# A change to a kernel

A Trainium2 kernel in Tile for eight cores. Each change is traced through the code before it is run; then its result is given, and at the end why.

## The inputs

From the reference program:

~~~python
D_MODEL = 1024
BATCH = 1
SEQ = 256
DEPTH = 2
GRID_W = 64
CTX_LEN = 256
QBLOCK = 128
ROPE_THETA = 10000.0
NORM_EPS = 1e-6
N_MOD = 6
MIX_WIDTH = D_MODEL
HEAD_DIM = 64
GQA_HEADS = 8
GQA_KV_HEADS = 2
GQA_GROUP = GQA_HEADS // GQA_KV_HEADS
GQA_WIDTH = GQA_HEADS * HEAD_DIM
DIFF_HEADS = 4
DIFF_QK_DIM = HEAD_DIM // 2
DIFF_V_DIM = HEAD_DIM
DIFF_WIDTH = DIFF_HEADS * DIFF_V_DIM
MLA_HEADS = 4
MLA_Q_RANK = 192
MLA_KV_RANK = 128
MLA_NOPE_DIM = 64
MLA_ROPE_DIM = 32
MLA_V_DIM = 64
MLA_WIDTH = MLA_HEADS * MLA_V_DIM
IN_SPLITS = (GQA_HEADS * HEAD_DIM, GQA_KV_HEADS * HEAD_DIM, GQA_KV_HEADS * HEAD_DIM,
             DIFF_HEADS * 2 * DIFF_QK_DIM, DIFF_HEADS * 2 * DIFF_QK_DIM, DIFF_HEADS * DIFF_V_DIM,
             MLA_Q_RANK, MLA_KV_RANK, MLA_ROPE_DIM)
IN_WIDTH = sum(IN_SPLITS)
D_FF_DENSE = 2816
N_EXPERTS = 8
TOP_K = 2
D_FF_EXPERT = 1792
kernel_name = "hybrid_diffusion_prefix_block"
~~~

The reference program's inputs, by name, type and shape, before any split over the cores:

~~~text
x: bfloat16 [1, 256, 1024]
c: bfloat16 [1, 1024]
ctx: bfloat16 [1, 256, 1024]
c_ctx: bfloat16 [1024]
w_mod: bfloat16 [2, 1024, 6144]
b_mod: bfloat16 [2, 6144]
g_attn: bfloat16 [2, 1024]
g_ffn: bfloat16 [2, 1024]
w_in: bfloat16 [2, 1024, 1888]
w_out: bfloat16 [2, 1024, 1024]
gqa_gq: bfloat16 [2, 64]
gqa_gk: bfloat16 [2, 64]
diff_lq1: bfloat16 [2, 32]
diff_lk1: bfloat16 [2, 32]
diff_lq2: bfloat16 [2, 32]
diff_lk2: bfloat16 [2, 32]
diff_gsub: bfloat16 [2, 64]
mla_gcq: bfloat16 [2, 192]
mla_gckv: bfloat16 [2, 128]
mla_wuq: bfloat16 [2, 192, 384]
mla_wukv: bfloat16 [2, 128, 512]
ffn_w_in: bfloat16 [1, 1024, 5632]
ffn_w_out: bfloat16 [1, 2816, 1024]
moe_router: bfloat16 [1, 1024, 8]
moe_w_in: bfloat16 [1, 8, 1024, 3584]
moe_w_out: bfloat16 [1, 8, 1792, 1024]
g_final: bfloat16 [1024]
~~~

## The kernel

This version passes the check below. Parts that the changes do not touch are left out, as marked.

~~~python
import ml_dtypes
import math
import numpy as np
import concourse.bass as bass
from concourse import mybir
F32 = mybir.dt.float32
F16 = mybir.dt.float16
B16 = mybir.dt.bfloat16
ALU = mybir.AluOpType
ACTF = mybir.ActivationFunctionType
AX = mybir.AxisListType
GROUPS = [list(range(8))]
# ... lines 13 to 44 left out
def _rope_tabs():
# ... lines 46 to 49 left out
    for n, dim in enumerate((64, 32)):
# ... lines 51 to 57 left out
        for R in range(8):
            sl = slice(R * 32, R * 32 + 32)
# ... lines 60 to 62 left out
def kernel(tc, ins, outs):
    nc = tc.nc
    V, A, G, T, S = nc.vector, nc.scalar, nc.gpsimd, nc.tensor, nc.sync
# ... lines 66 to 78 left out
    pidv = V.partition_id()
    SWAP = [i ^ 1 for i in range(32)]
    st = ExitStack()
    with st:
        cp = st.enter_context(tc.sbuf_pool(name="cp", bufs=1))
        wp = st.enter_context(tc.sbuf_pool(name="wp", bufs=1))
        ap_ = st.enter_context(tc.sbuf_pool(name="act", bufs=1))
        a2 = st.enter_context(tc.sbuf_pool(name="act2", bufs=2))
        pp = st.enter_context(tc.psum_pool(name="pp", bufs=2))
        def ps(tag):
            return pp.tile([128, 512], F32, name="p" + tag, tag=tag)
        def ps16(tag):
            return pp.tile([128, 1024], F16, name="q" + tag, tag=tag)
# ... lines 92 to 103 left out
        S.dma_start(out=cvec[:, 0:1], in_=ins["c"][:, :].rearrange("o p -> p o"))
        A.dma_start(out=cvec[:, 1:2], in_=ins["c_ctx"][:].unsqueeze(1))
        wmod = {0: wp.tile([128, 6144], B16, name="wmod", tag="wmod")}
        S.dma_start(out=wmod[0][:, 0:1024], in_=ins["w_mod"][0, :, 0:1024])
        A.dma_start(out=wmod[0][:, 1024:2048], in_=ins["w_mod"][0, :, 1024:2048])
        xin = cp.tile([64, 1024], B16, name="xin")
        S.dma_start(out=xin[0:32, :], in_=ins["x"][0, :, :])
        A.dma_start(out=xin[32:64, :], in_=ins["ctx"][0, :, :])
        cst = cp.tile([128, NC], B16, name="cst")
        S.dma_start(out=cst[:], in_=cdram[:, :])
        bst = cp.tile([112, 128], B16, name="bst")
        S.dma_start(out=bst[0:96, :], in_=ins["b_mod"][:, :].rearrange("l (t p) -> (l t) p", p=128))
        S.dma_start(out=bst[96:112, :], in_=ins["g_attn"][:, :].rearrange("l (t p) -> (l t) p", p=128))
        rope = cp.tile([128, 4, 32], F32, name="rope")
        S.dma_start(out=rope[:], in_=rdram[bass.ds(pid, 1), :, :].rearrange("o p (a b) -> (o p) a b", a=4))
        gst = cp.tile([12, 128], B16, name="gst")
        V.memset(gst[:], 0.0)
        G.dma_start(out=gst[0:2, :], in_=ins["mla_gcq"][:, 0:128])
        G.dma_start(out=gst[2:4, :], in_=ins["mla_gckv"][:, :])
        G.dma_start(out=gst[4:6, 0:64], in_=ins["mla_gcq"][:, 128:192])
        for i, k in enumerate(("gqa_gq", "gqa_gk", "diff_gsub")):
            G.dma_start(out=gst[6 + 2 * i:8 + 2 * i, :].rearrange("l (h d) -> l h d", h=2), in_=ins[k][:, :].unsqueeze(1).to_broadcast([2, 2, 64]))
        win = {}
        def load_win(l, gate=None):
            w = wp.tile([128, 8, 1888], B16, name="win", tag="win")
            src = ins["w_in"][l].rearrange("(k p) c -> p k c", p=128)
# ... lines 130 to 152 left out
        blk = cp.tile([128, 128], F32, name="blk")
# ... lines 154 to 156 left out
        o128 = cp.tile([128, 128], F32, name="o128")
# ... lines 158 to 166 left out
        def rsqrt(o, i):
            A.activation(o, i, ACTF.Ln, bias=epsc[:])
            A.activation(o, o, ACTF.Exp, scale=-0.5)
        mods = {l: cp.tile([128, 48, 2], F32, name="mods%d" % l) for l in (0, 1)}
        bgT = cp.tile([128, 112], F32, name="bgT")
        def mod_send(l, t0, t1):
            n = t1 - t0
            p = ps("pa")
            for t in range(t0, t1):
                T.matmul(p[:, (t - t0) * 4:(t - t0) * 4 + 4], lhsT=wmod[l][:, t * 128:(t + 1) * 128], rhs=scv[:].rearrange("p a b -> p (a b)"), start=True, stop=True)
            snd = ap_.tile([128, n, 2], F32, name="msnd", tag="msnd%d" % n)
            return snd, V.tensor_reduce(snd[:], p[:, 0:n * 4].rearrange("p (a v h) -> p a v h", v=2, h=2), AX.X, ALU.add)
# ... lines 179 to 183 left out
        def gather_all(*pairs):
            outs_ = []
            for src, tag in pairs:
                outs_.append(a2.tile([128, 8] + list(src.shape[1:]), src.dtype, name="ag_" + tag, tag=tag))
            with tc.collective(replica_groups=GROUPS, shared_outs=[o[:] for o in outs_], sems=len(outs_)) as cc:
                inc = [cc.remote_dma_broadcast_einops(o[:], p[0][:], remote_sem=s, repeat="R p a b -> S p R a b") for o, p, s in zip(outs_, pairs, cc.sems)]
                for o, i, s in zip(outs_, inc, cc.sems):
                    cc.wait_inc(s, i, acquire=[o[:]])
            return outs_
        def rms_scaled(n0, n):
            sq = a2.tile([128, 8, n], B16, name="sq", tag="ha" if n == 64 else "sq")
            A.activation(sq[:], xr[:, :, n0:n0 + n], ACTF.Square)
            p = ps("po")
# ... lines 197 to 205 left out
        def fill(p, n):
            for i in range(n):
                T.matmul(p[:, 0:448], lhsT=oneb[:], rhs=cst[:, 0:448], start=True, stop=True)
        def gain_scale(l, which, v):
            n = v.stop - v.start
            sc, g = (8, bgT[:, 96 + l * 8:104 + l * 8]) if which == "attn" else (32, gT[:, 12 + l * 8:20 + l * 8])
            t = cp.tile([128, 8, n], F32, name="gs%s%d%d" % (which, l, v.start))
            V.scalar_tensor_tensor(t[:], mods[l][:, sc:sc + 8, v], 1.0, g.unsqueeze(2).to_broadcast([128, 8, n]), ALU.add, ALU.mult)
            return t
        def rope_apply(t, P, n, tab, E=None):
            E = E or V
            sh = a2.tile([128, 4, 32], F32, name="rsh", tag="rsh", bufs=3)
            V.stream_shuffle(sh[0:P, 0:n, :], t, SWAP)
            c = rope[0:P, 2 * tab].unsqueeze(1).to_broadcast([P, n, 32])
            s = rope[0:P, 2 * tab + 1].unsqueeze(1).to_broadcast([P, n, 32])
# ... lines 221 to 315 stand in the diff
                pC, sqc = e["pC"], e["sqc"]
# ... lines 317 to 325 stand in the diff
                        cqf = ap_.tile([128, n], F32, name="cqf%d" % j, tag="cqf%d" % j)
                        V.scalar_tensor_tensor(cqf[0:P], pC[0:P, j * n:(j + 1) * n], g, rsc[0:P], ALU.mult, ALU.mult)
                        A.copy(cqh[0:P, j, 0], cqf[0:P])
                        V.tensor_tensor(cqh[0:P, j, 1], cqf[0:P], cqh[0:P, j, 0], ALU.subtract)
                    else:
                        V.scalar_tensor_tensor(cqh[0:P, j, 0], pC[0:P, j * n:(j + 1) * n], g, rsc[0:P], ALU.mult, ALU.mult)
            def qG():
                p = e["pD"] = ps("pt")
# ... lines 334 to 340 stand in the diff
                t = e["wkT"] = wp.tile([128, 2, 128], B16, name="wkT", tag="wkT")
                for hd in range(4):
                    T.transpose(p[(hd % 2) * 64:(hd % 2) * 64 + 64, (hd // 2) * 128:(hd // 2) * 128 + 128], wukv[:, hd * 128:hd * 128 + 64], identb)
                V.tensor_copy(t[:].rearrange("p a b -> p (a b)"), p[:, 0:256])
            def qU():
                cqh = e["cqh"]
                pu, pr = ps("pa"), ps("pa")
                for t in range(2):
                    for j, P in ((0, 128), (1, 64)):
                        for x in range(terms):
                            for b in range(2):
                                T.matmul(pu[b * 64:b * 64 + 64, t * n:(t + 1) * n],
                                         lhsT=wuq[0:P, j, (2 * t + b) * 96:(2 * t + b) * 96 + 64],
                                         rhs=cqh[0:P, j, x], start=(j == 0 and x == 0), stop=(j == 1 and x == terms - 1))
                for hd in range(4):
                    for j, P in ((0, 128), (1, 64)):
# ... lines 357 to 372 stand in the diff
                    for t in range(2):
                        for x in range(terms):
                            T.matmul(pq[:, t * n:(t + 1) * n], lhsT=e["wkT"][sl, t, :], rhs=e["qnh"][sl, t, x], start=(x == 0), stop=(x == terms - 1))
                    pq_ = pq[:, 0:2 * n].rearrange("p (t v b) -> p t v b", t=2, v=nv)
                    hi = qab[:, 0].rearrange("p v (t a) b -> p a t v b", a=2)[:, par]
                    A.copy(hi, pq_)
                    if terms == 2:
# ... lines 380 to 417 stand in the diff
            V.tensor_copy(cf[:], cvec[:])
            th = cp.tile([128, 2], F32, name="cth")
            A.activation(th[:], cf[:], ACTF.Exp, scale=-1.0)
            sf = cp.tile([128, 2], F32, name="csf")
            V.tensor_scalar(th[:], th[:], 1e30, 1.0, ALU.min, ALU.add)
            V.reciprocal(th[:], th[:])
            V.tensor_tensor(sf[:], cf[:], th[:], ALU.mult)
            scv = cp.tile([128, 2, 2], F16, name="scv")
            V.tensor_copy(scv[:, :, 0], sf[:])
            V.tensor_tensor(scv[:, :, 1], sf[:], scv[:, :, 0], ALU.subtract)
            identb, trib = C("ident"), C("tri")
            idh = cp.tile([128, 128], F16, name="idh")
            V.tensor_copy(idh[:], C("ident"))
# ... lines 431 to 444 left out
            gst2 = cp.tile([24, 128], B16, name="gst2")
            G.dma_start(out=gst2[0:16, :], in_=ins["g_ffn"][:, :].rearrange("l (t p) -> (l t) p", p=128))
            G.dma_start(out=gst2[16:24, :], in_=ins["g_final"][:].rearrange("(t p) -> t p", p=128))
# ... lines 448 to 450 left out
            pb = pp.tile([128, 1024], B16, name="pbT", tag="po")
            T.transpose(pb[:, 0:112], bst[:], identb[0:112, 0:112])
            V.tensor_copy(bgT[:], pb[:, 0:112])
            xr = cp.tile([128, 8, 64], F32, name="xr")
            px = pp.tile([128, 1024], B16, name="pxT", tag="po")
            for k in range(8):
                T.transpose(px[:, k * 64:(k + 1) * 64], xin[:, k * 128:(k + 1) * 128], identb[0:64, 0:64])
            V.tensor_copy(xr[:].rearrange("p a b -> p (a b)"), px[:, 0:512])
            rst0 = rms_scaled(0, 64)
            mod_sum(0, 0, 16, gather_all((m0["snd"], "yr"))[0])
# ... lines 461 to 473 stand in the diff
            gT = cp.tile([128, 36], F32, name="gT")
            V.tensor_copy(gT[:, 0:12], pg[:, 0:12])
            V.tensor_scalar(gT[:, 0:2], gT[:, 0:2], 96 ** -0.5, None, ALU.mult)
            V.tensor_scalar(gT[:, 4:6], gT[:, 4:6], 96 ** -0.5, None, ALU.mult)
            V.tensor_scalar(gT[:, 6:8], gT[:, 6:8], 0.125, None, ALU.mult)
            gcol = {}
            for l in range(2):
                li = 0.8 - 0.6 * math.exp(-0.3 * l)
                V.tensor_scalar(gT[:, 10 + l:11 + l], gT[:, 10 + l:11 + l], 1.0 - li, None, ALU.mult)
                for i, k in enumerate(("cqa", "ckv", "cqb", "q", "k", "sub")):
                    gcol[k + str(l)] = gT[:, 2 * i + l:2 * i + l + 1]
# ... lines 485 to 487 left out
            for i in range(2):
                V.tensor_tensor(lp[:, i], lamst[:, 2 * i], lamst[:, 2 * i + 1], ALU.mult)
            ls = cp.tile([128, 2, 2], F32, name="lams")
            V.tensor_reduce(ls[:], lp[:], AX.X, ALU.add)
            A.activation(ls[:], ls[:], ACTF.Exp)
            for l in range(2):
# ... lines 494 to 503 stand in the diff
            nk = N // 128
            oT = a2.tile([128, 8, 32], F16, name="oT", tag="oT")
# ... lines 506 to 512 stand in the diff
                def fS():
# ... lines 514 to 533 stand in the diff
                        first(i)
                    pe = e["pe"] = a2.tile([128, 512], F16, name="pe", tag="pe", bufs=3)
                    sm = e["sm"] = a2.tile([128, 1], F32, name="sm", tag="sm", bufs=4)
                    A.activation(pe[:, 0:N], sc[:, 0:N], ACTF.Exp, bias=nm[:], accum_out=sm[:])
                def fR():
                    rc = a2.tile([128, 1], F32, name="rc", tag="rc", bufs=4)
                    V.reciprocal(rc[:], e["sm"][:])
                    dg = e["dg"] = a2.tile([128, 128], F16, name="dg", tag="dg", bufs=3)
                    if u[0] == "d":
                        V.tensor_scalar(dg[:, 0:64], patdh[:], rc[:], sgn[:, l:l + 1], ALU.mult, ALU.mult)
                    else:
                        V.tensor_scalar(dg[:], idh[:], rc[:], None, ALU.mult)
                def fT():
                    pt = ps("pt")
                    for kt in range(nk):
                        b0 = (kt // 2) * 256
                        T.matmul(pt[:, kt * M:(kt + 1) * M], lhsT=e["pe"][:, b0 + kt % 2:b0 + 256:2], rhs=e["dg"][:, 0:M], start=True, stop=True)
                    ptb = e["ptb"] = a2.tile([128, 512], F16, name="ptb", tag="ptb")
                    A.copy(ptb[:, 0:nk * M], pt[:, 0:nk * M])
# ... lines 553 to 565 stand in the diff
                        for kt in range(nk):
                            T.matmul(po[:, 0:128], lhsT=vt(kt)[:, 384:512], rhs=ptb[:, kt * 128:(kt + 1) * 128], start=(kt == 0), stop=(kt == nk - 1))
                        oc = e["oc"] = a2.tile([128, 128], F16, name="oc", tag="oc")
                        V.tensor_copy(oc[:], po[:, 0:128])
                    else:
                        t = int(u[1])
                        if t == 0:
                            acc["d"] = ps("po")
                        for hh in range(2):
                            h = 2 * t + hh
                            for kt in range(nk):
                                T.matmul(acc["d"][hh * 64:hh * 64 + 64, t * 32:t * 32 + 32], lhsT=vt(kt)[:, 128 + h * 64:192 + h * 64],
                                         rhs=ptb[:, kt * 64 + hh * 32:kt * 64 + hh * 32 + 32], start=(kt == 0), stop=(kt == nk - 1))
                        if t == 1:
                            sq = e["sq"] = a2.tile([128, 64], F32, name="sqd", tag="sqd")
# ... lines 581 to 583 left out
                def fF():
                    if u == "m":
                        po = ps("pa")
# ... lines 587 to 591 left out
                        pss = ps("pa")
# ... lines 593 to 598 left out
        def pipeline(us, after=None):
            for i in range(len(us) + 4):
                for d, k in enumerate("SRTOF"):
                    if 0 <= i - d < len(us):
                        us[i - d][k]()
                if after and i in after:
                    after[i]()
        def residual(l, chunk, v, p):
            sl = slice(v * 32, v * 32 + 32)
            t = a2.tile([128, 8, 32], F32, name="rt", tag="rt")
            V.tensor_tensor(t[:], p, mods[l][:, chunk * 8:chunk * 8 + 8, v].unsqueeze(2).to_broadcast([128, 8, 32]), ALU.mult)
            V.tensor_tensor(xr[:, :, sl], xr[:, :, sl], t[:], ALU.add)
        def out_proj(l, v, oT, nfill=0):
            w = wout[l]
            p = ps("pa")
# ... lines 614 to 618 left out
        def a2a(ysend):
            yr = a2.tile([128, 8, 256], F16, name="yr", tag="yr")
            with tc.collective(replica_groups=GROUPS, shared_outs=[yr[:]], sems=1) as cc:
                inc = cc.remote_dma_broadcast_einops(yr[:], ysend[:], remote_sem=cc.sems[0], rearrange="R p S f -> S p R f")
                cc.wait_inc(cc.sems[0], inc, acquire=[yr[:]])
            return yr
        def sum8(yr, nfill=0):
            p = ps("pt")
            fill(p, nfill)
            for R in range(8):
                T.matmul(p[:, 0:256], lhsT=idh[:], rhs=yr[:, R], start=(R == 0), stop=(R == 7))
            return p[:, 0:256].rearrange("p (a b) -> p a b", a=8)
        def modulated(o, xh, l, sh, g, v):
            V.tensor_tensor(xh, xh, g.unsqueeze(2).to_broadcast([128, 8, 32]), ALU.mult)
            V.tensor_tensor(o, xh, mods[l][:, sh:sh + 8, v].unsqueeze(2).to_broadcast([128, 8, 32]), ALU.add)
        def ffn_norm(l, v):
            xh = rms_scaled(v * 32, 32)
            h2 = a2.tile([128, 8, 32], F16, name="h2", tag="h2")
            modulated(h2[:], xh[:], l, 24, gffn[l, v][:, :, 0], v)
            return h2
        def glu(g, u, o, M, n):
            tt = a2.tile([128, 256], F32, name="glt", tag="glt", bufs=3)
            t = tt[0:M, 0:n]
            A.activation(t, g, ACTF.Exp, scale=-1.0)
            V.tensor_scalar(t, t, 1e30, 1.0, ALU.min, ALU.add)
            A.activation(t, t, ACTF.Ln)
            A.activation(t, t, ACTF.Exp, scale=-1.0)
            V.tensor_tensor(t, g, t, ALU.mult)
# ... lines 647 to 653 stand in the diff
                    T.matmul(p[0:M, gu * 256:(gu + 1) * 256], lhsT=wf1[:, k, gu * 352 + m * 128:gu * 352 + m * 128 + M],
                             rhs=ha[:, :, k, :], start=(k == 0), stop=(k == 7))
            glu(p[0:M, 0:256], p[0:M, 256:512], ac[0:M, m], M, 256)
        def ffn_down(ac):
            ysend = a2.tile([128, 8, 8, 32], F16, name="ysend", tag="ysend")
            py = [ps("pa"), ps("pa"), ps("po"), ps("po")]
# ... lines 660 to 670 left out
        def load_ffn_and_later(gate):
# ... lines 672 to 680 left out
            wmod[1] = wp.tile([128, 6144], B16, name="wmod", tag="wmod")
# ... lines 682 to 687 left out
            wm1a = wp.tile([128, 8, 2, 896], B16, name="wm1a")
            for k in range(8):
                wdma(wm1a[:, k], srcw1[:, k, :, 0:896])
            wrt = cp.tile([128, 8, 8], B16, name="wrt")
            wdma(wrt[:], ins["moe_router"][0].rearrange("(k p) e -> p k e", p=128))
        wf1 = wf2 = wm1a = wrt = srcw1 = srcw2 = None
# ... lines 694 to 707 stand in the diff
                (ha[0],) = gather_all((ffn_norm(0, 0), "ha"))
            def mods0():
# ... lines 710 to 716 stand in the diff
            ac0 = a2.tile([128, 3, 256], F16, name="ac", tag="ac")
            for m in range(3):
                ffn_up(ha[0], m, ac0, 2 if m == 0 else 0)
            yr0 = a2a(ffn_down(ac0))
            ac1 = a2.tile([128, 3, 256], F16, name="ac", tag="ac")
            for m in range(2):
                ffn_up(ha[1], m, ac1)
            mod_sum(1, 0, 48, rcv1)
            g1 = gain_scale(1, "attn", slice(0, 2))
            gffn[1, 0] = gain_scale(1, "ffn", slice(0, 1))
            residual(0, 5, 0, sum8(yr0))
            ffn_up(ha[1], 2, ac1)
            xh = rms_scaled(0, 32)
            h1 = ap_.tile([128, 8, 1, 64], F16, name="h1", tag="h1")
# ... lines 731 to 747 stand in the diff
        for a, b in ((0, 256), (256, 512), (512, 896)):
            for g in range(2):
                wdma(wm1b[:, :, g, a:b], srcw1[:, :, g, 896 + a:896 + b], g1b[0])
        wm2 = {}
        k = 0
        for name, n in (("wmod", 6), ("wf1", 5), ("wf2", 3)):
            t = wp.tile([128, n, 1024], B16, name=name, tag=name)
            for j in range(0, n, 2):
                e = min(n, j + 2)
                wdma(t[:, j:e], srcw2[:, k + j:k + e, :])
            for j in range(n):
                wm2[k + j] = t[:, j]
            k += n
        h2 = ffn_norm(1, 0)
# ... lines 762 to 769 stand in the diff
        lg = ap_.tile([32, 8], F32, name="lg")
        V.tensor_copy(lg[:], plg[0:32, 0:8])
        top = ap_.tile([32, 8], F32, name="top")
        V.max(top[:], lg[:])
        nm1 = ap_.tile([32, 1], F32, name="nm1")
        V.tensor_scalar(nm1[:], top[:, 0:1], -1.0, None, ALU.mult)
        ex = ap_.tile([32, 8], F32, name="ex")
        A.activation(ex[:], lg[:], ACTF.Exp, bias=nm1[:])
        em = ap_.tile([32, 8], F32, name="em")
        V.scalar_tensor_tensor(em[:], lg[:], top[:, 1:2], ex[:], ALU.is_ge, ALU.mult)
# ... lines 780 to 797 stand in the diff
        V.tensor_tensor(mkb[:], mk[:, 0:1], mk[:, 1:2], ALU.add)
        ppos = ps("po")
        T.matmul(ppos[:, 0:1], lhsT=trib, rhs=mkb[:], start=True, stop=True)
        T.matmul(ppos[:, 1:2], lhsT=oneb[:], rhs=mkb[:], start=True, stop=True)
        pos = ap_.tile([128, 2], F32, name="pos")
        V.tensor_copy(pos[:, 0:1], ppos[:, 0:1])
        V.tensor_tensor(pos[:, 1:2], pos[:, 0:1], mk[:, 0:1], ALU.add)
        cnti = ap_.tile([1, 1], mybir.dt.int32, name="cnti")
        V.tensor_copy(cnti[:], ppos[0:1, 1:2])
        ysend = a2.tile([128, 8, 8, 32], F16, name="ysend", tag="ysend")
# ... lines 808 to 818 left out
                p = ps("pa")
# ... lines 820 to 833 left out
                p = ps("ps")
# ... lines 835 to 844 left out
                p = ps("pt")
# ... lines 846 to 849 left out
                p = ps("pa")
# ... lines 851 to 873 left out
        fa = ap_.tile([128, 2, 1024], B16, name="kg", tag="kg")
        with tc.collective(replica_groups=GROUPS, shared_outs=[fa[:]], sems=1) as cc:
            inc = cc.remote_dma_broadcast_einops(fa[:], fo[:], remote_sem=cc.sems[0], repeat="R (a b) f -> S (R a) b f", sizes={"b": 2})
            cc.wait_inc(cc.sems[0], inc, acquire=[fa[:]])
        S.dma_start(out=out[0].rearrange("(p b) d -> p b d", b=2), in_=fa[:])
~~~

## The check

Each version is built for the chip and then run in the instruction-level simulator with its race detector on. The run must end, and the outputs must be finite and agree with the reference within bounds. A version can fail by a data race, a semaphore race, a deadlock, NaN or inf, wrong values, a read of memory that it has not written, or a refusal by the build. The simulator fills memory that was never written with NaN and refuses most reads of bytes that still belong to an earlier tile. Tile gives a tile its slot at its first write; tiles of one tag take their slots in the order in which the code first writes them, while other ready work may be reordered; a deadlock over slots is found when the kernel is built.

## Change 1, to the kernel above

~~~diff
--- before.py
+++ after.py
@@ -221,95 +221,116 @@
             E.tensor_tensor(t, t, c, ALU.mult)
             E.tensor_tensor(sh[0:P, 0:n, :], sh[0:P, 0:n, :], s, ALU.mult)
             E.tensor_tensor(t, t, sh[0:P, 0:n, :], ALU.add)
-        def proj(o, w, a, b, h, sl, terms, M0=0):
-            for k in range(8):
-                for j in range(terms):
+        def proj(o, w, a, b, h, sl, terms):
+            for j in range(terms):
+                for k in range(8):
                     T.matmul(o, lhsT=w[:, k, a:b], rhs=h[:, k, j, sl], start=(k == 0 and j == 0), stop=(k == 7 and j == terms - 1))
-        def qkv(l, h, nv, terms, nfill):
+        def split(dst, src, eng, terms):
+            eng.tensor_copy(dst[:, 0], src) if eng is not A else A.copy(dst[:, 0], src)
+            if terms == 2:
+                (eng if eng is G else V).tensor_tensor(dst[:, 1], src, dst[:, 0], ALU.subtract)
+        def kv_stages(l, h, vs_, terms, nfill=0):
+            w = win[l]
+            v0, n = vs_[0], 32 * len(vs_)
+            al = slice(v0 * 32, v0 * 32 + n)
+            lat = v0 == 0
+            r, e = {}, {}
+            def kA():
+                p = e["pA"] = ps("pa")
+                fill(p, nfill)
+                proj(p[:, 0:n], w, 512, 640, h, al, terms)
+                proj(p[:, n:2 * n], w, 1728, 1856, h, al, terms)
+                sq = e["sqk"] = ap_.tile([128, 2, n], F32, name="sqk", tag="sqk")
+                A.activation(sq[:].rearrange("p a b -> p (a b)"), p[:, 0:2 * n], ACTF.Square)
+            def kB():
+                p = ps("ps")
+                for i in range(2):
+                    proj(p[:, i * n:i * n + n], w, 1024 + i * 128, 1152 + i * 128, h, al, 1)
+                proj(p[0:32, 2 * n:3 * n], w, 1856, 1888, h, al, terms)
+                kr = e["kr"] = ap_.tile([32, n], F32, name="kr", tag="kr")
+                f2 = e["f2k"] = ap_.tile([128, 2, n], F32, name="f2k", tag="f2k")
+                A.copy(f2[:].rearrange("p a b -> p (a b)"), p[:, 0:2 * n])
+                A.copy(kr[:], p[0:32, 2 * n:3 * n])
+            def kN():
+                pA = e["pA"]
+                p = ps("po")
+                T.matmul(p[:, 0:n], lhsT=blk[:], rhs=e["sqk"][:, 0], start=True, stop=True)
+                T.matmul(p[:, n:2 * n], lhsT=o128[:], rhs=e["sqk"][:, 1], start=True, stop=True)
+                rs = ap_.tile([128, 2, n], F32, name="rsk", tag="rsk")
+                rsqrt(rs[:].rearrange("p a b -> p (a b)"), p[:, 0:2 * n])
+                kf = ap_.tile([128, 2, n], F32, name="kf", tag="kf")
+                V.scalar_tensor_tensor(kf[:, 0], pA[:, 0:n], gcol["k%d" % l], rs[:, 0], ALU.mult, ALU.mult)
+                V.scalar_tensor_tensor(kf[:, 1], pA[:, n:2 * n], gcol["ckv%d" % l], rs[:, 1], ALU.mult, ALU.mult)
+                if lat:
+                    rope_apply(kf[:, 0:1, 0:32], 128, 1, 0)
+                ks = e["ks"] = ap_.tile([128, terms, 2, n], F16, name="ks", tag="ks")
+                split(ks, kf[:], V, terms)
+            def kD():
+                kr, f2 = e["kr"], e["f2k"]
+                dk = e["dk"] = ap_.tile([128, 2, n], F16, name="dk", tag="dk")
+                if lat:
+                    rope_apply(f2[:, :, 0:32], 128, 2, 1)
+                V.tensor_copy(dk[:], f2[:])
+                if lat:
+                    rope_apply(kr[:, 0:32].unsqueeze(1), 32, 1, 1)
+                krs = e["krs"] = ap_.tile([32, terms, n], F16, name="krs", tag="krs")
+                split(krs, kr[:], V, terms)
+            def kV():
+                p = ps("ps")
+                proj(p[:, 0:n], w, 640, 768, h, al, 1)
+                for i in range(2):
+                    proj(p[:, (1 + i) * n:(2 + i) * n], w, 1280 + i * 128, 1408 + i * 128, h, al, 1)
+                vf = e["vf"] = ap_.tile([128, 4, n], F16, name="vf", tag="vf")
+                V.tensor_copy(vf[:, 3], e["ks"][:, 0, 1])
+                A.copy(vf[:, 0:3].rearrange("p a b -> p (a b)"), p[:, 0:3 * n])
+            def kT():
+                p = ps16("pt")
+                for i in (3, 0, 1, 2):
+                    T.transpose(p[0:n, i * 128:(i + 1) * 128], e["vf"][:, i], idh[:])
+                vs = e["vs"] = ap_.tile([n, 512], F16, name="vs", tag="vs")
+                V.tensor_copy(vs[:], p[0:n, 0:512])
+            def kX():
+                vs = e["vs"]
+                if lat:
+                    kg = ap_.tile([128, 8, 2 * terms, n], F16, name="kg", tag="kg")
+                    krg = ap_.tile([32, 8, terms, n], F16, name="krg", tag="krg")
+                    dkg = ap_.tile([128, 8, 2, n], F16, name="dkg", tag="dkg")
+                    vg = ap_.tile([128, len(vs_), 2, 512], F16, name="vg", tag="vg")
+                    kg, krg, dkg, vg = kg[:], krg[:], dkg[:], vg[:]
+                else:
+                    m = 16 * terms * n
+                    kx = a2.tile([128, m + 16 * n + 8 * terms * n], F16, name="kx", tag="ha")
+                    kg = kx[:, 0:m].rearrange("p (r a t) -> p r a t", r=8, t=n)
+                    dkg = kx[:, m:m + 16 * n].rearrange("p (r a t) -> p r a t", r=8, t=n)
+                    krg = kx[0:32, m + 16 * n:].rearrange("p (r a t) -> p r a t", r=8, t=n)
+                    vg = a2.tile([128, len(vs_), 2, 512], F16, name="vgx", tag="ha")[:]
+                with tc.collective(replica_groups=GROUPS, shared_outs=[kg, krg, dkg, vg], sems=3 + len(vs_)) as cc:
+                    s = cc.sems
+                    inc = [cc.remote_dma_broadcast_einops(kg, e["ks"][:].rearrange("p e a t -> p (e a) t"), remote_sem=s[0], repeat="R p a t -> S p R a t"),
+                           cc.remote_dma_broadcast_einops(dkg, e["dk"][:], remote_sem=s[1], repeat="R p a t -> S p R a t"),
+                           cc.remote_dma_broadcast_einops(krg, e["krs"][:], remote_sem=s[2], repeat="R p a t -> S p R a t")]
+                    dst = [kg, dkg, krg]
+                    for i in reversed(range(len(vs_))):
+                        inc.append(cc.remote_dma_broadcast_einops(vg[:, i], vs[i * 32:i * 32 + 32, :], remote_sem=s[len(inc)],
+                                                                  repeat="R (a b) f -> S (R a) b f", sizes={"b": 2}))
+                        dst.append(vg[:, i])
+                    for i, d in enumerate(dst):
+                        cc.wait_inc(s[i], inc[i], acquire=[d])
+                for i, v in enumerate(vs_):
+                    sl = slice(i * 32, i * 32 + 32)
+                    r[v] = dict(kg=kg[:, :, :, sl], krg=krg[:, :, :, sl], dkg=dkg[:, :, :, sl], vg=vg[:, i])
+            return r, dict(kA=kA, kB=kB, kN=kN, kD=kD, kV=kV, kT=kT, kX=kX)
+        def q_stages(l, h, nv, terms):
             w = win[l]
             wuq, wukv = wsm[l]
-            al = slice(0, 64)
             n = 32 * nv
             ql = slice(0, n)
             r, e = {}, {}
-            def split(dst, src, eng):
-                eng.tensor_copy(dst[:, 0], src) if eng is not A else A.copy(dst[:, 0], src)
-                if terms == 2:
-                    (eng if eng is G else V).tensor_tensor(dst[:, 1], src, dst[:, 0], ALU.subtract)
-            def kA():
-                p = e["pA"] = ps("pa")
-                fill(p, nfill)
-                proj(p[:, 0:64], w, 512, 640, h, al, terms)
-                proj(p[:, 64:128], w, 1728, 1856, h, al, terms)
-                sq = e["sqk"] = ap_.tile([128, 2, 64], F32, name="sqk", tag="sqk")
-                A.activation(sq[:].rearrange("p a b -> p (a b)"), p[:, 0:128], ACTF.Square)
-            def kB():
-                p = ps("ps")
-                for i in range(2):
-                    proj(p[:, i * 64:i * 64 + 64], w, 1024 + i * 128, 1152 + i * 128, h, al, terms)
-                proj(p[0:32, 128:192], w, 1856, 1888, h, al, terms)
-                kr = e["kr"] = ap_.tile([32, 64], F32, name="kr", tag="kr")
-                f2 = e["f2k"] = ap_.tile([128, 2, 64], F32, name="f2k", tag="f2k")
-                A.copy(f2[:].rearrange("p a b -> p (a b)"), p[:, 0:128])
-                A.copy(kr[:], p[0:32, 128:192])
-            def kN():
-                pA = e["pA"]
-                p = ps("po")
-                T.matmul(p[:, 0:64], lhsT=blk[:], rhs=e["sqk"][:, 0], start=True, stop=True)
-                T.matmul(p[:, 64:128], lhsT=o128[:], rhs=e["sqk"][:, 1], start=True, stop=True)
-                rs = ap_.tile([128, 2, 64], F32, name="rsk", tag="rsk")
-                rsqrt(rs[:].rearrange("p a b -> p (a b)"), p[:, 0:128])
-                kf = ap_.tile([128, 2, 64], F32, name="kf", tag="kf")
-                V.scalar_tensor_tensor(kf[:, 0], pA[:, 0:64], gcol["k%d" % l], rs[:, 0], ALU.mult, ALU.mult)
-                V.scalar_tensor_tensor(kf[:, 1], pA[:, 64:128], gcol["ckv%d" % l], rs[:, 1], ALU.mult, ALU.mult)
-                rope_apply(kf[:, 0:1, 0:32], 128, 1, 0)
-                ks = e["ks"] = ap_.tile([128, terms, 2, 64], F16, name="ks", tag="ks")
-                split(ks, kf[:], V)
-            def kD():
-                kr, f2 = e["kr"], e["f2k"]
-                dk = e["dk"] = ap_.tile([128, 2, 64], F16, name="dk", tag="dk")
-                rope_apply(f2[:, :, 0:32], 128, 2, 1)
-                V.tensor_copy(dk[:], f2[:])
-                rope_apply(kr[:, 0:32].unsqueeze(1), 32, 1, 1)
-                krs = e["krs"] = ap_.tile([32, terms, 64], F16, name="krs", tag="krs")
-                split(krs, kr[:], V)
-            def kV():
-                p = ps("ps")
-                proj(p[:, 0:64], w, 640, 768, h, al, terms)
-                for i in range(2):
-                    proj(p[:, 64 + i * 64:128 + i * 64], w, 1280 + i * 128, 1408 + i * 128, h, al, terms)
-                vf = e["vf"] = ap_.tile([128, 4, 64], F16, name="vf", tag="vf")
-                V.tensor_copy(vf[:, 3], e["ks"][:, 0, 1])
-                A.copy(vf[:, 0:3].rearrange("p a b -> p (a b)"), p[:, 0:192])
-            def kT():
-                p = ps16("pt")
-                for i in (3, 0, 1, 2):
-                    T.transpose(p[0:64, i * 128:(i + 1) * 128], e["vf"][:, i], idh[:])
-                vs = e["vs"] = ap_.tile([64, 512], F16, name="vs", tag="vs")
-                V.tensor_copy(vs[:], p[0:64, 0:512])
-            def kX():
-                kg = r["kg"] = ap_.tile([128, 8, 2 * terms, 64], F16, name="kg", tag="kg")
-                krg = r["krg"] = ap_.tile([32, 8, terms, 64], F16, name="krg", tag="krg")
-                dkg = r["dkg"] = ap_.tile([128, 8, 2, 64], F16, name="dkg", tag="dkg")
-                vg = r["vg"] = ap_.tile([128, 2, 2, 512], F16, name="vg", tag="vg")
-                vs = e["vs"]
-                with tc.collective(replica_groups=GROUPS, shared_outs=[kg[:], krg[:], dkg[:], vg[:]], sems=5) as cc:
-                    s = cc.sems
-                    i0 = cc.remote_dma_broadcast_einops(kg[:], e["ks"][:].rearrange("p e a t -> p (e a) t"), remote_sem=s[0], repeat="R p a t -> S p R a t")
-                    i2 = cc.remote_dma_broadcast_einops(dkg[:], e["dk"][:], remote_sem=s[2], repeat="R p a t -> S p R a t")
-                    i1 = cc.remote_dma_broadcast_einops(krg[:], e["krs"][:], remote_sem=s[1], repeat="R p a t -> S p R a t")
-                    i3 = cc.remote_dma_broadcast_einops(vg[:, 1], vs[32:64, :], remote_sem=s[3], repeat="R (a b) f -> S (R a) b f", sizes={"b": 2})
-                    i4 = cc.remote_dma_broadcast_einops(vg[:, 0], vs[0:32, :], remote_sem=s[4], repeat="R (a b) f -> S (R a) b f", sizes={"b": 2})
-                    cc.wait_inc(s[0], i0, acquire=[kg[:]])
-                    cc.wait_inc(s[2], i2, acquire=[dkg[:]])
-                    cc.wait_inc(s[1], i1, acquire=[krg[:]])
-                    cc.wait_inc(s[3], i3, acquire=[vg[:, 1]])
-                    cc.wait_inc(s[4], i4, acquire=[vg[:, 0]])
             def qC():
                 p = e["pC"] = ps("pa")
                 proj(p[:, 0:n], w, 1536, 1664, h, ql, terms)
                 proj(p[0:64, n:2 * n], w, 1664, 1728, h, ql, terms)
-                sqc = e["sqc"] = ap_.tile([128, 2, n], F32, name="sqc", tag="sqc%d" % n)
+                sqc = e["sqc"] = ap_.tile([128, 2, n], F32, name="sqc", tag="sqc")
                 A.activation(sqc[:, 0], p[:, 0:n], ACTF.Square)
                 A.activation(sqc[0:64, 1], p[0:64, n:2 * n], ACTF.Square)
             def qCn():
@@ -317,9 +338,9 @@
                 pst = ps("po")
                 T.matmul(pst[:, 0:n], lhsT=o192[:], rhs=sqc[:, 0], start=True, stop=False)
                 T.matmul(pst[:, 0:n], lhsT=o192[0:64, :], rhs=sqc[0:64, 1], start=False, stop=True)
-                rsc = ap_.tile([128, n], F32, name="rsc", tag="rsc%d" % n)
+                rsc = ap_.tile([128, n], F32, name="rsc", tag="rsc")
                 rsqrt(rsc[:], pst[:, 0:n])
-                cqh = e["cqh"] = ap_.tile([128, 2, 2, n], F16, name="cqh", tag="cqh%d" % n)
+                cqh = e["cqh"] = ap_.tile([128, 2, 2, n], F16, name="cqh", tag="cqh")
                 for j, (P, key) in enumerate(((128, "cqa"), (64, "cqb"))):
                     g = gcol[key + str(l)][0:P]
                     if terms == 2:
@@ -334,7 +355,7 @@
                 for i in range(4):
                     for kv in range(2):
                         proj(p[kv * 64:kv * 64 + 64, i * n:i * n + n], w, kv * 256 + i * 64, kv * 256 + i * 64 + 64, h, ql, terms)
-                sq = e["sqq"] = ap_.tile([128, 4, n], F32, name="sqq", tag="sqq%d" % n)
+                sq = e["sqq"] = ap_.tile([128, 4, n], F32, name="sqq", tag="sqq")
                 A.activation(sq[:].rearrange("p a b -> p (a b)"), p[:, 0:4 * n], ACTF.Square)
             def qK():
                 p = pp.tile([128, 1024], B16, name="pwk", tag="po")
@@ -357,16 +378,16 @@
                         for x in range(terms):
                             T.matmul(pr[0:32, hd * n:(hd + 1) * n], lhsT=wuq[0:P, j, hd * 96 + 64:hd * 96 + 96],
                                      rhs=cqh[0:P, j, x], start=(j == 0 and x == 0), stop=(j == 1 and x == terms - 1))
-                qnh = e["qnh"] = ap_.tile([128, 2, 2, n], F16, name="qnh", tag="qnh%d" % n)
+                qnh = e["qnh"] = ap_.tile([128, 2, 2, n], F16, name="qnh", tag="qnh")
                 pu_ = pu[:, 0:2 * n].rearrange("p (a b) -> p a b", a=2)
                 A.copy(qnh[:, :, 0], pu_)
                 if terms == 2:
                     V.tensor_tensor(qnh[:, :, 1], pu_, qnh[:, :, 0], ALU.subtract)
-                qr = ap_.tile([32, nv, 4, 32], F32, name="qr", tag="qr%d" % n)
+                qr = ap_.tile([32, nv, 4, 32], F32, name="qr", tag="qr")
                 A.copy(qr[:].rearrange("p v a b -> p a v b"), pr[0:32, 0:4 * n].rearrange("p (a v b) -> p a v b", a=4, v=nv))
                 e["qr"] = qr
             def qB():
-                qab = r["qab"] = ap_.tile([128, terms, nv, 4, 32], F16, name="qab", tag="qab%d" % n)
+                qab = r["qab"] = ap_.tile([128, terms, nv, 4, 32], F16, name="qab", tag="qab")
                 for par in range(2):
                     pq = ps("ps")
                     sl = slice(par * 64, par * 64 + 64)
@@ -380,38 +401,38 @@
                         V.tensor_tensor(qab[:, 1].rearrange("p v (t a) b -> p a t v b", a=2)[:, par], pq_, hi, ALU.subtract)
                 qr = e["qr"]
                 rope_apply(qr[:, 0], 32, 4, 1, G)
-                qrs = r["qr"] = ap_.tile([32, terms, nv, 4, 32], F16, name="qrs", tag="qrs%d" % n)
-                split(qrs, qr[:], G)
+                qrs = r["qr"] = ap_.tile([32, terms, nv, 4, 32], F16, name="qrs", tag="qrs")
+                split(qrs, qr[:], G, terms)
             def qD():
                 p = ps("ps")
                 for i in range(2):
-                    proj(p[:, i * n:(1 + i) * n], w, 768 + i * 128, 896 + i * 128, h, ql, terms)
-                f2 = e["f2q"] = ap_.tile([128, 2, n], F32, name="f2q", tag="f2q%d" % n)
+                    proj(p[:, i * n:(1 + i) * n], w, 768 + i * 128, 896 + i * 128, h, ql, 1)
+                f2 = e["f2q"] = ap_.tile([128, 2, n], F32, name="f2q", tag="f2q")
                 A.copy(f2[:].rearrange("p a b -> p (a b)"), p[:, 0:2 * n])
             def qN():
                 pD = e["pD"]
                 sq = e["sqq"]
                 pst = ps("po")
                 T.matmul(pst[:, 0:4 * n], lhsT=blk[:], rhs=sq[:].rearrange("p a b -> p (a b)"), start=True, stop=True)
-                rs = ap_.tile([128, 4, n], F32, name="rsq", tag="rsq%d" % n)
+                rs = ap_.tile([128, 4, n], F32, name="rsq", tag="rsq")
                 rsqrt(rs[:].rearrange("p a b -> p (a b)"), pst[:, 0:4 * n])
-                qg = ap_.tile([128, nv, 4, 32], F32, name="qg", tag="qg%d" % n)
+                qg = ap_.tile([128, nv, 4, 32], F32, name="qg", tag="qg")
                 pDq = pD[:, 0:4 * n].rearrange("p (a b) -> p a b", a=4)
                 for v in range(nv):
                     sl = slice(v * 32, v * 32 + 32)
                     V.scalar_tensor_tensor(qg[:, v], pDq[:, :, sl], gcol["q%d" % l], rs[:, :, sl], ALU.mult, ALU.mult)
                 rope_apply(qg[:, 0], 128, 4, 0)
-                qgs = r["qg"] = ap_.tile([128, terms, nv, 4, 32], F16, name="qgs", tag="qgs%d" % n)
-                split(qgs, qg[:], A)
+                qgs = r["qg"] = ap_.tile([128, terms, nv, 4, 32], F16, name="qgs", tag="qgs")
+                split(qgs, qg[:], A, terms)
             def qR():
                 f2 = e["f2q"]
                 rope_apply(f2[:, :, 0:32], 128, 2, 1, G)
-                bd = r["bd"] = ap_.tile([128, 2, nv, 4, 32], F16, name="bd", tag="bd%d" % n)
+                bd = r["bd"] = ap_.tile([128, 2, nv, 4, 32], F16, name="bd", tag="bd")
                 for v in range(nv):
                     for t in range(2):
                         G.tensor_tensor(bd[:, t, v], f2[:, t, v * 32:v * 32 + 32].unsqueeze(1).to_broadcast([128, 4, 32]),
                                         mbd[:].unsqueeze(2).to_broadcast([128, 4, 32]), ALU.mult)
-            return r, dict(kA=kA, kB=kB, kN=kN, kD=kD, kV=kV, kT=kT, kX=kX, qC=qC, qCn=qCn, qG=qG, qK=qK, qU=qU, qB=qB, qD=qD, qN=qN, qR=qR)
+            return r, dict(qC=qC, qCn=qCn, qG=qG, qK=qK, qU=qU, qB=qB, qD=qD, qN=qN, qR=qR)
         hand = {mybir.EngineType.PE, mybir.EngineType.DVE, mybir.EngineType.Activation}
         with tc.manual_schedule(engines=hand):
             cf = cp.tile([128, 2], F32, name="cf")
@@ -461,13 +482,16 @@
             g0 = gain_scale(0, "attn", slice(0, 2))
             h = ap_.tile([128, 8, 2, 64], F16, name="hh", tag="hh")
             hf = a2.tile([128, 8, 64], F32, name="hf", tag="ysend")
-            for a in (0, 4):
-                k = slice(a, a + 4)
-                V.tensor_tensor(hf[:, k], xr[:, k], rst0[:].unsqueeze(1).to_broadcast([128, 4, 64]), ALU.mult)
+            parts = ((slice(0, 5), V), (slice(5, 8), G))
+            for k, E in parts:
+                n = k.stop - k.start
+                E.tensor_tensor(hf[:, k], xr[:, k], rst0[:].unsqueeze(1).to_broadcast([128, n, 64]), ALU.mult)
                 x_ = hf[:, k].rearrange("p k (v t) -> p (k v) t", v=2)
-                V.tensor_tensor(x_, x_, g0[:, k].rearrange("p k v -> p (k v)").unsqueeze(2).to_broadcast([128, 8, 32]), ALU.mult)
-                V.tensor_tensor(x_, x_, mods[0][:, k].rearrange("p k v -> p (k v)").unsqueeze(2).to_broadcast([128, 8, 32]), ALU.add)
+                E.tensor_tensor(x_, x_, g0[:, k].rearrange("p k v -> p (k v)").unsqueeze(2).to_broadcast([128, 2 * n, 32]), ALU.mult)
+                E.tensor_tensor(x_, x_, mods[0][:, k].rearrange("p k v -> p (k v)").unsqueeze(2).to_broadcast([128, 2 * n, 32]), ALU.add)
+            for k, E in parts:
                 A.copy(h[:, k, 0], hf[:, k])
+            for k, E in parts:
                 V.tensor_tensor(h[:, k, 1], hf[:, k], h[:, k, 0], ALU.subtract)
             pg = pp.tile([128, 1024], B16, name="pgT", tag="po")
             T.transpose(pg[:, 0:12], gst[:], identb[0:12, 0:12])
@@ -494,10 +518,12 @@
                 li = 0.8 - 0.6 * math.exp(-0.3 * l)
                 V.scalar_tensor_tensor(lam[:, l:l + 1], ls[:, 0, l:l + 1], li, ls[:, 1, l:l + 1], ALU.add, ALU.subtract)
                 V.scalar_tensor_tensor(sgn[:, l:l + 1], j01[:, 1:2], lam[:, l:l + 1], j01[:, 0:1], ALU.mult, ALU.add)
-            q, stg = qkv(0, h, 2, 2, 8)
-            for k in ("kA", "kB", "kN", "qC", "kD", "kV", "qCn", "kT", "kX", "qG", "qK", "qU", "qN", "qD", "qB", "qR"):
+            kv, stg = kv_stages(0, h, (0, 1), 2, 8)
+            q, stq = q_stages(0, h, 2, 2)
+            stg.update(stq)
+            for k in ("kA", "kN", "kB", "qC", "kD", "kV", "qCn", "kT", "kX", "qK", "qG", "qD", "qN", "qU", "qB", "qR"):
                 stg[k]()
-        def units(l, v, q, first=None):
+        def units(l, v, q, kv, first=None):
             wukv = wsm[l][1]
             kst = (1,) if v == 1 else (1, 0)
             N = 256 * len(kst)
@@ -506,7 +532,7 @@
             acc = {}
             terms = ((0, 0), (0, 1), (1, 0)) if l == 0 else ((0, 0),)
             def vt(kt):
-                return q["vg"][:, kst[kt // 2], kt % 2]
+                return kv[kst[kt // 2]]["vg"][:, kt % 2]
             def make(u):
                 e = {}
                 M = 64 if u[0] == "d" else 128
@@ -514,20 +540,20 @@
                     sc = e["sc"] = ps("ps")
                     fill(sc, 1)
                     for i, ks_ in enumerate(kst):
-                        kl = slice(ks_ * 32, ks_ * 32 + 32)
+                        kk = kv[ks_]
                         o = sc[:, i * 256:(i + 1) * 256]
                         if u[0] == "g":
                             pr = slice(int(u[1]) * 64, int(u[1]) * 64 + 64)
                             for x, y in terms:
-                                T.matmul(o, lhsT=q["qg"][pr, x, v], rhs=q["kg"][pr, :, 2 * y, kl], start=(x + y == 0), stop=((x, y) == terms[-1]))
+                                T.matmul(o, lhsT=q["qg"][pr, x, v], rhs=kk["kg"][pr, :, 2 * y], start=(x + y == 0), stop=((x, y) == terms[-1]))
                         elif u == "m":
                             for x, y in terms:
-                                T.matmul(o, lhsT=q["qab"][:, x, v], rhs=q["kg"][:, :, 2 * y + 1, kl], start=(x + y == 0), stop=False)
+                                T.matmul(o, lhsT=q["qab"][:, x, v], rhs=kk["kg"][:, :, 2 * y + 1], start=(x + y == 0), stop=False)
                             for x, y in terms:
-                                T.matmul(o, lhsT=q["qr"][:, x, v], rhs=q["krg"][:, :, y, kl], start=False, stop=((x, y) == terms[-1]))
+                                T.matmul(o, lhsT=q["qr"][:, x, v], rhs=kk["krg"][:, :, y], start=False, stop=((x, y) == terms[-1]))
                         else:
                             t = int(u[1])
-                            T.matmul(o, lhsT=q["bd"][:, t, v], rhs=q["dkg"][:, :, t, kl], start=True, stop=True)
+                            T.matmul(o, lhsT=q["bd"][:, t, v], rhs=kk["dkg"][:, :, t], start=True, stop=True)
                     nm = a2.tile([128, 1], F32, name="nm", tag="nm", bufs=4)
                     i = V.tensor_reduce(nm[:], sc[:, 0:N], AX.X, ALU.max, negate=True)
                     if u == "g0" and first is not None:
@@ -553,13 +579,13 @@
                 def fO():
                     ptb = e["ptb"]
                     if u[0] == "g":
-                        kv = int(u[1])
-                        if kv == 0:
+                        hv = int(u[1])
+                        if hv == 0:
                             acc["g"] = ps("po")
                         for kt in range(nk):
-                            T.matmul(acc["g"][kv * 64:kv * 64 + 64, 0:128], lhsT=vt(kt)[:, kv * 64:kv * 64 + 64], rhs=ptb[:, kt * 128:(kt + 1) * 128],
+                            T.matmul(acc["g"][hv * 64:hv * 64 + 64, 0:128], lhsT=vt(kt)[:, hv * 64:hv * 64 + 64], rhs=ptb[:, kt * 128:(kt + 1) * 128],
                                      start=(kt == 0), stop=(kt == nk - 1))
-                        if kv == 1:
+                        if hv == 1:
                             V.tensor_copy(oT[:, 0:4].rearrange("p a b -> p (a b)"), acc["g"][:, 0:128])
                     elif u == "m":
                         po = ps("pa")
@@ -647,7 +673,7 @@
             V.tensor_tensor(o, t, u, ALU.mult)
         def ffn_up(ha, m, ac, nfill=0):
             M = 128 if m < 2 else 96
-            p = ps("ps")
+            p = ps("ps" if m < 2 else "pt")
             fill(p, nfill)
             for gu in range(2):
                 for k in range(8):
@@ -694,14 +720,13 @@
         gffn = {}
         with tc.manual_schedule(engines=hand):
             rcv0 = []
-            def late_mods():
-                pg = pp.tile([128, 1024], B16, name="pgT", tag="po")
-                T.transpose(pg[:, 0:24], gst2[:], identb[0:24, 0:24])
-                V.tensor_copy(gT[:, 12:36], pg[:, 0:24])
-                snd, _ = mod_send(0, 16, 48)
-                rcv0.extend(gather_all((snd, "yr")))
-            oT0, uL = units(0, 0, q, load_ffn_and_later)
-            oT1, uC = units(0, 1, q)
+            pg = pp.tile([128, 1024], B16, name="pgT", tag="po")
+            T.transpose(pg[:, 0:24], gst2[:], identb[0:24, 0:24])
+            V.tensor_copy(gT[:, 12:36], pg[:, 0:24])
+            snd, _ = mod_send(0, 16, 48)
+            rcv0.extend(gather_all((snd, "yr")))
+            oT0, uL = units(0, 0, q, kv, load_ffn_and_later)
+            oT1, uC = units(0, 1, q, kv)
             ha, st1 = {}, {}
             def fin_lat():
                 out_proj(0, 0, oT0)
@@ -710,7 +735,7 @@
                 mod_sum(0, 16, 48, rcv0[0])
                 gffn[0, 0] = gain_scale(0, "ffn", slice(0, 1))
                 gffn[0, 1] = gain_scale(0, "ffn", slice(1, 2))
-            pipeline([uL[0], uL[1], uC[0], uC[1], uL[2], uL[3], uL[4], uC[2], uC[3], uC[4]], {3: late_mods, 9: mods0, 10: fin_lat})
+            pipeline([uL[0], uL[1], uC[0], uL[2], uL[3], uL[4], uC[1], uC[2], uC[3], uC[4]], {6: mods0, 9: fin_lat})
             out_proj(0, 1, oT1, 3)
             snd1, _ = mod_send(1, 0, 48)
             ha[1], rcv1 = gather_all((ffn_norm(0, 1), "ha"), (snd1, "yr"))
@@ -731,17 +756,24 @@
             modulated(h1[:, :, 0, 0:32], xh[:], 1, 0, g1[:, :, 0], 0)
             yr1 = a2a(ffn_down(ac1))
             load_wout(1)
-            q, stg = qkv(1, h1, 1, 1, 2)
-            for k in ("qK", "qC", "qG", "qD", "qCn"):
+            q, stg = q_stages(1, h1, 1, 1)
+            kv, stl = kv_stages(1, h1, (0,), 1)
+            kvc, stc = kv_stages(1, h1, (1,), 1)
+            stg.update(stl)
+            for k in ("qK", "qC", "kA", "qG", "kB", "qCn", "kN", "kV", "qD", "kD"):
                 stg[k]()
-            residual(0, 5, 1, sum8(yr1, 2))
+            residual(0, 5, 1, sum8(yr1))
             xh = rms_scaled(32, 32)
-            stg["qU"]()
+            for k in ("kT", "kX", "qU"):
+                stg[k]()
             modulated(h1[:, :, 0, 32:64], xh[:], 1, 0, g1[:, :, 1], 1)
-            for k in ("kA", "kB", "kN", "kD", "kV", "kT", "kX", "qN", "qB", "qR"):
+            for k in ("kA", "kN", "kB", "kD", "kV", "kT", "kX"):
+                stc[k]()
+            for k in ("qN", "qB", "qR"):
                 stg[k]()
+            kv.update(kvc)
             g1b = []
-            oT, u1 = units(1, 0, q, g1b.append)
+            oT, u1 = units(1, 0, q, kv, g1b.append)
             pipeline(u1)
             out_proj(1, 0, oT)
         wm1b = wp.tile([128, 8, 2, 896], B16, name="wm1b", tag="win")
@@ -762,8 +794,9 @@
         ptm = ps16("pt")
         for k in range(8):
             T.transpose(ptm[0:32, k * 128:(k + 1) * 128], h2[:, k], idh[:])
-        htm = ap_.tile([32, 1024], F16, name="htm", tag="htm")
-        V.tensor_copy(htm[:], ptm[0:32, :])
+        htm = ap_.tile([32, 1040], F16, name="htm", tag="htm")
+        A.copy(htm[:, 0:512], ptm[0:32, 0:512])
+        A.copy(htm[:, 512:1024], ptm[0:32, 512:1024])
         plg = ps("po")
         for k in range(8):
             T.matmul(plg[0:32, 0:8], lhsT=h2[:, k], rhs=wrt[:, k], start=(k == 0), stop=(k == 7))
@@ -780,18 +813,13 @@
         es = ap_.tile([32, 1], F32, name="es")
         V.reduce_sum(es[:], em[:], AX.X)
         V.reciprocal(es[:], es[:])
-        gt = ap_.tile([32, 8], F32, name="gt")
-        V.tensor_scalar(gt[:], em[:], es[:], None, ALU.mult)
-        hta = ap_.tile([128, 2, 1024], F16, name="vg", tag="vg")
-        gta = ap_.tile([128, 2, 8], F32, name="gta")
-        with tc.collective(replica_groups=GROUPS, shared_outs=[hta[:], gta[:]], sems=2) as cc:
-            s = cc.sems
-            i0 = cc.remote_dma_broadcast_einops(hta[:], htm[:], remote_sem=s[0], repeat="R (a b) f -> S (R a) b f", sizes={"b": 2})
-            i1 = cc.remote_dma_broadcast_einops(gta[:], gt[:], remote_sem=s[1], repeat="R (a b) f -> S (R a) b f", sizes={"b": 2})
-            cc.wait_inc(s[0], i0, acquire=[hta[:]])
-            cc.wait_inc(s[1], i1, acquire=[gta[:]])
+        V.tensor_scalar(htm[:, 1024:1040].bitcast(F32), em[:], es[:], None, ALU.mult)
+        hta = a2.tile([128, 2, 1040], F16, name="hta", tag="ha")
+        with tc.collective(replica_groups=GROUPS, shared_outs=[hta[:]], sems=1) as cc:
+            inc = cc.remote_dma_broadcast_einops(hta[:], htm[:], remote_sem=cc.sems[0], repeat="R (a b) f -> S (R a) b f", sizes={"b": 2})
+            cc.wait_inc(cc.sems[0], inc, acquire=[hta[:]])
         ge = ap_.tile([128, 2], F32, name="ge")
-        V.tensor_copy(ge[:].unsqueeze(2), gta[:, :, bass.ds(pidv, 1)])
+        gei = V.tensor_copy(ge[:].unsqueeze(2), hta[:, :, 1024:1040].bitcast(F32)[:, :, bass.ds(pidv, 1)])
         mk = ap_.tile([128, 2], F32, name="mk")
         V.tensor_scalar(mk[:], ge[:], 0.0, None, ALU.is_gt)
         mkb = ap_.tile([128, 1], B16, name="mkb")
~~~

### Trace

1. Hunks in diff order.
- `proj`: loop order becomes j outside k.
- `qkv` splits into `kv_stages` (32 or 64 tokens) and `q_stages`. `split` moves out. Diff q/k and all of V use one term.
- The context path of layer 1 receives into `kx` and `vgx`, a2 tag `ha`.
- The `%d` tags of the query side merge.
- `hf` splits over k: 0..4 on V, 5..7 on G.
- Layer 0 stage order changes. `units` takes `kv`.
- `ffn_up` m=2 moves to PSUM tag `pt`.
- `late_mods` runs before the pipeline. Unit order and hooks change.
- Layer 1 runs latent keys, then context keys.
- The router gates ride in `htm[:, 1024:1040]`. `hta` takes tag `ha`.

2. `proj` flags. With terms=2 the first trip is j=0,k=0 with start, trip 9 is j=1,k=0 without it, and the last is j=1,k=7 with stop. Sixteen matmuls, one start, one stop. Does a start in the same bank break a neighbour? In `kA` the group at `p[:, 0:n]` ends before the one at `p[:, n:2 * n]` begins. Clearing the bits of a finished group leaves its data, as the Trainium skill's PSUM page says, so nothing is lost.

3. Layer 0 keys. `vs_`=(0,1) gives n=64, al=0:64, lat true. `kB` writes 0:64, 64:128 and 128:192, as before. `kX`: 5 semaphores; inc holds kg s0, dkg s1, krg s2, then i=1 with `s[len(inc)]`=s3 and i=0 with s4. `dst` has the same order, so each wait meets its own increment.

4. Readers of `kv`. `kg[:, :, :, sl]` is [128,8,4,32], and `kk["kg"][pr, :, 2 * y]` is [64,8,32], so 256 columns. `r[v]["vg"]` is [128,2,512], and `vt` indexes kt%2. For kst=(1,0), kt=0,1 takes kv[1] and kt=2,3 takes kv[0], matching score columns 0:256 and 256:512. Inside `fO` the local was called `kv`; it is now `hv`, so it does not hide the argument. `fF` is partly left out; its printed lines use neither.

5. Layer 1 context receive: n=32, terms=1, so m=512. `kx` has 512+512+256=1280 columns. kg 8·2·32=512 fits, dkg 512:1024 fits, krg takes 1024:1280 on partitions 0:32, 8·1·32=256. Are partitions 32:127 of the last part read? `krg` is read only through `kx[0:32, ...]`, so unwritten bytes stay unread.

6. Slots of `ha` (bufs 2): the 64-token square, ha[0], ha[1], kx, vgx, hta. The last read of ha[1] is `ffn_up(ha[1], 2, ac1)`, ahead of `yr1`, and ha[0] ended earlier, so kx and vgx both find a slot without waiting on a later instruction. hta follows the layer 1 `pipeline(u1)`, the last reader of kx and vgx. Remote writes into a peer's slot go through `tc.collective(... shared_outs=[kg, krg, dkg, vg])`, which names every target. Slot size grows from 4096 B to 2·1040·2=4160 B, while many `%d` tags and `gta` go: space shrinks overall.

7. Reuse of bufs=1 tiles between `stl` and `stc`: sqk, kr, f2k, rsk, kf, ks, dk, krs, vf, vs. All of `stl` through kX is issued before `stc["kA"]`. The second `ks` must wait for the sends of the first. Those sends need peers' kg, vg slots, last read in the layer 0 pipeline, not anything in `stc`. No cycle. The reads of h1 at 0:32 precede the write of 32:64, and `stc` reads 32:64 after `modulated(h1[:, :, 0, 32:64], ...)`.

8. PSUM in layer 1. `qC` holds one `pa`, `kA` the other; `qCn` and `kN` end them before `qU` asks for two. `pt`: pD is held from qG to qN, while sum8, kT and kT pass one by one through the other slot; the passing code already sent two tiles (sum8, kT) past pD, and each here is emptied by a V instruction before the next. Layer 0: kA pa, kN po, kB ps, qC pa, qCn po, kT pt, qG pt, qN reads pD, then qU takes two pa after qCn and kN released them. All read bytes are earlier: kV needs ks from kN, qB needs wkT from qK and qnh from qU.

9. Does the new unit order strand a `po` slot? C0 is index 2, its O at i=5 takes acc["g"]; C1 is index 6, its O at i=9 ends it. Between them L2..L4 need one acc["d"], ended by the O of the second d, at i=7. Two live, two slots. The next acc["d"] is for C2 or later, O at i≥10. `fin_lat` at 9 runs after F of index 5=L4, so oT0 is complete, and `rms_scaled` finds po free.

10. Hook at 6: `mods0` calls mod_sum while both po slots may be held. If mod_sum used `po` it could stall. Its body is left out, so nothing printed gives a fault; `gain_scale` is V only. It writes mods 16:48 and gffn before `fin_lat` at 9 reads them; rcv0 is filled before the pipeline. Step 6's ha[0] gather also stays behind.

11. Early `mod_send(0, 16, 48)`: reads wmod[0] before `load_ffn_and_later` makes wmod[1] of the same tag. That is the easier order. gst2 is filled by G DMAs in the previous block.

12. `hf` on G: k=5..7, n=3, broadcasts [128,3,64] and [128,6,32]; mods and g0 are SBUF. `rst0` is produced in left-out lines of rms_scaled; a PSUM tile would be refused on G, but the printed lines show no such thing. Chained G operations keep each element on its own partition, and `A.copy(h[:, k, 0], hf[:, k])` depends on them by tile access. Both slices of h are written before `proj`.

13. `ffn_up` m=2 in `pt`: M=96, 512 columns, one bank. The pt tile between the two m=2 tiles comes from sum8 and is read at once by residual.

14. Gates. `htm[:, 1024:1040].bitcast(F32)` is [32,8] at byte 2048, a multiple of 4. A copies fill 0:1024, so all 1040 are written before the send. On arrival the row pitch 1040 F16 is 520 F32, even, offset 512; `[:, :, bass.ds(pidv, 1)]` picks [128,2,1]. (R a) is 8·16=128 partitions. One semaphore, one increment. The printed remainder uses neither `gt` nor `gta`; `gei` is merely unused.

15. Precision. The dropped term is the low half of h for diff q/k and V, whose results are stored as F16 anyway (`dk`, `bd`, `vf`). The weights are bf16, exact in the product. GQA and MLA q/k keep two terms. The added error is of the size of the existing rounding; a router tie could in principle flip, but layer 1 already runs with one term.

16. Weighing. No certain fault was met. Leftover doubts are mod_sum's PSUM use, where rst0 lives, and the rounding. The riskiest new access is the context receive into `kx`/`vgx` over slots of ha[0] and ha[1]; it is closed by `shared_outs=[kg, krg, dkg, vg]` together with `ffn_up(ha[1], 2, ac1)` standing before it. The forecast is a pass.

Verdict before the run: it passes the check (chance of passing: 84 in 100).

### Result

The version produced NaN or inf.

~~~text
concourse.bass_interp.WorkerFailure: Worker process crashed during simulation: 6 (exit code 1), 7 (exit code 1)
Worker 6 raised bass_rust.NonfiniteError: htm_2365 has 2 nan elements, 0.006009615384615385%
(The other workers' errors are in this exception's `raised`, and on stderr.)
~~~

## Trying a fix

Worker 6's `htm_2365` has 2 NaN elements, 0.0060096 percent, which is 2 of 32·1040 = 33280, so the count takes `htm` as F16. `V.tensor_scalar(htm[:, 1024:1040].bitcast(F32), ...)` stores eight fp32 gates there, and the send reads `htm[:]` as F16. The low 16 mantissa bits of an fp32 gate are arbitrary; with bits 14 to 10 all set and any lower bit set they spell an F16 NaN. The gates themselves can be finite. Putting them in an F16 tile set this off. The message is about sender `htm`, but receiver `hta` has the same typing. A repair needs a carrier type in which both kinds of bytes are finite. F32 is one: its exponent is all ones only if the upper F16 is at least 0x7F80 in magnitude, itself a NaN. A separate gate transfer would undo the packing.

~~~diff
--- before.py
+++ after.py
@@ -795,7 +795,8 @@
         for k in range(8):
             T.transpose(ptm[0:32, k * 128:(k + 1) * 128], h2[:, k], idh[:])
-        htm = ap_.tile([32, 1040], F16, name="htm", tag="htm")
-        A.copy(htm[:, 0:512], ptm[0:32, 0:512])
-        A.copy(htm[:, 512:1024], ptm[0:32, 512:1024])
+        htm = ap_.tile([32, 520], F32, name="htm", tag="htm")
+        htm16 = htm[:].bitcast(F16)
+        A.copy(htm16[:, 0:512], ptm[0:32, 0:512])
+        A.copy(htm16[:, 512:1024], ptm[0:32, 512:1024])
         plg = ps("po")
         for k in range(8):
@@ -814,11 +815,12 @@
         V.reduce_sum(es[:], em[:], AX.X)
         V.reciprocal(es[:], es[:])
-        V.tensor_scalar(htm[:, 1024:1040].bitcast(F32), em[:], es[:], None, ALU.mult)
-        hta = a2.tile([128, 2, 1040], F16, name="hta", tag="ha")
-        with tc.collective(replica_groups=GROUPS, shared_outs=[hta[:]], sems=1) as cc:
-            inc = cc.remote_dma_broadcast_einops(hta[:], htm[:], remote_sem=cc.sems[0], repeat="R (a b) f -> S (R a) b f", sizes={"b": 2})
-            cc.wait_inc(cc.sems[0], inc, acquire=[hta[:]])
+        V.tensor_scalar(htm[:, 512:520], em[:], es[:], None, ALU.mult)
+        htr = a2.tile([128, 2, 520], F32, name="hta", tag="ha")
+        with tc.collective(replica_groups=GROUPS, shared_outs=[htr[:]], sems=1) as cc:
+            inc = cc.remote_dma_broadcast_einops(htr[:], htm[:], remote_sem=cc.sems[0], repeat="R (a b) f -> S (R a) b f", sizes={"b": 2})
+            cc.wait_inc(cc.sems[0], inc, acquire=[htr[:]])
+        hta = htr[:].bitcast(F16)
         ge = ap_.tile([128, 2], F32, name="ge")
-        gei = V.tensor_copy(ge[:].unsqueeze(2), hta[:, :, 1024:1040].bitcast(F32)[:, :, bass.ds(pidv, 1)])
+        gei = V.tensor_copy(ge[:].unsqueeze(2), htr[:, :, 512:520][:, :, bass.ds(pidv, 1)])
         mk = ap_.tile([128, 2], F32, name="mk")
         V.tensor_scalar(mk[:], ge[:], 0.0, None, ALU.is_gt)
~~~

Finite F16 pairs and finite gates are all finite as F32, so neither `htm` nor the received tile can show a NaN made only by the view. Row bytes stay 2080, and slots, tags and the one semaphore count are unchanged. The new risks are the narrowing bitcast from F32 to F16 and left-out readers of `hta`, which now get a [128, 2, 1040] view instead of a tile. A later fault in the expert part or in the rounding could also have been hidden. Chance of passing: 84 in 100.

The patched version passed the check.

The pass confirms that the F16 typing of the gate bytes caused the stop; the patched version was not run on a chip. The same bytes travel in the same 2080-byte rows, so the patch quiets the check and repairs no arithmetic. It gives up nothing of the packing and adds no order. The typing of `htm` and of the receiver was not tested separately. That left-out readers accept `hta` as a view was a guess, and the build accepted it.

## Why change 1 failed

The rule comes from the message: a tensor's elements have to be finite in the dtype under which the check reads them, whatever the bytes mean to the program. `ALU.is_ge` against `top[:, 1:2]` normally leaves two gates per token, so 64 low halves on 32 tokens; about one pattern in 32 has the all-ones F16 exponent. Before the change, `gt` and `gta` carried the gates as F32.

On a chip only the typing of the failing version differs from the patched one: its source and destination are both F16, the Trainium skill's DMA page calls the default operation a memcpy, and the receiver restores the bits with `.bitcast(F32)` (not run).

The trace in hindsight. Step 14 went wrong. It visited `htm[:, 1024:1040].bitcast(F32)` and checked alignment, the 1040-column pitch, the F32 offset 512, that every column was written, and the semaphore. It did not ask under which dtype the send reads those columns. It treated bits placed through a bitcast as neutral until they are cast back.

The printed code gave the lead: `htm` is allocated as `F16` and is sent as `htm[:]` with no bitcast, under a check that demands finite values.

Step 16 then ranked the receive into `kx` and `vgx` as the riskiest access, and left the only reinterpreted payload out of its doubts. Its conclusion that no certain fault was met rested on that gap.

To carry over. When a change puts values of one dtype into a tile of a float dtype through a bitcast, check every access that still names those bytes in the tile's own dtype, a DMA send included, because the simulator may meet a NaN or inf pattern there. With fp32 values in an F16 tile the low halves are such bytes.
